# A change to a kernel

A Trainium2 kernel in raw Bass. Each change is traced through the code before it is run; then its result is given, and at the end why.

## The inputs

From the reference program:

~~~python
D_MODEL = 1024
BATCH = 1
SEQ = 512
DEPTH = 2
PLE_DIM = 256
HEAD_DIM = 64
SB_WIDTH = D_MODEL // 4
SB_HEADS = SB_WIDTH // HEAD_DIM
MLA_WIDTH = D_MODEL // 2
MLA_HEADS = MLA_WIDTH // HEAD_DIM
MLA_NOPE_DIM = 64
MLA_ROPE_DIM = 32
MLA_V_DIM = HEAD_DIM
MLA_Q_RANK = 384
MLA_KV_RANK = 256
CONV_WIDTH = D_MODEL // 4
CONV_K = 3
MIX_WIDTH = SB_WIDTH + MLA_WIDTH + CONV_WIDTH
IN_SIZES = (SB_WIDTH, SB_WIDTH, SB_WIDTH,
            MLA_Q_RANK, MLA_KV_RANK, MLA_ROPE_DIM,
            CONV_WIDTH, CONV_WIDTH, CONV_WIDTH)
IN_WIDTH = sum(IN_SIZES)
D_FF = 2816
Q_BLOCK = 128
ROPE_BASE = 10000.0
EPS = 1e-6
NEG_INF = -1e30
N_HEADS_A = 12
N_KV_A = 4
IDX_HEADS = 8
IDX_DIM = 64
IDX_ROPE_DIM = 32
TOPK_MAX = 256
DIL_PATTERNS = ((128, 1), (512, 4), (2048, 16))
HEADS_PER_DIL = 4
N_MEM_HEADS = 4
MEM_TOKENS = 256
D_FF_2 = ((8 * D_MODEL // 3 + 255) // 256) * 256
BLK = 128
ROPE_THETA = 10000.0
NEG = -1e30
A_IN = sum(A_SIZES)
B_IN = sum(B_SIZES)
def setup_inputs(seed=0):
    out = dict(first_inputs(seed))
    for name, value in second_inputs(seed + 1).items():
        if name != "x":
            out[name + "_2"] = value
    return out
def setup_inputs(seed=0):
    import zlib
    import numpy as np
    out = dict(_drawn_inputs(seed))
    spreads = {}
    factors = {'g_mla_q': 6.565,
     'g_mla_kv': 4.512,
     'g_ple_pre': 3.488,
     'l0_norm_mix_2': 7.922,
     'l0_norm_mem_2': 8.0,
     'l0_norm_ffn_2': 7.766,
     'l1_norm_mix_2': 8.0,
     'l1_norm_mem_2': 22.373,
     'l1_norm_ffn_2': 21.551}
    for name, (base, spread) in spreads.items():
        noise = np.random.default_rng([zlib.crc32(name.encode()), seed]).standard_normal(out[name].shape)
        drawn = base * np.exp(spread * noise) if base else spread * noise
        out[name] = __import__('jax').numpy.asarray(drawn.astype(out[name].dtype))
    for name, factor in factors.items():
        out[name] = (out[name] * factor).astype(out[name].dtype)
    return out
~~~

## The kernel

This version passes the check below. Parts that the changes do not touch are left out, as marked.

~~~python
from contextlib import ExitStack, contextmanager
from dataclasses import dataclass
import numpy as np
import concourse.bass as bass
from concourse import mybir
P = 128
D, S, DEPTH = 1024, 512, 2
KD = D // P
QB = S // P
PLE = 256
HD = 64
FF = 2816
# ... lines 13 to 26 left out
TILES = 8
# ... lines 28 to 38 left out
RING = 4
# ... lines 40 to 57 left out
LOG_EXP = "natural_log_exp_and_others"
# ... lines 59 to 76 left out
    def full(self, s, k=1):
        self.items[s.name] = self.items.get(s.name, 0) + k
        return self._value(s) + self.credit.get(s.name, 0)
# ... lines 80 to 98 left out
def program(nc, A, trips):
# ... lines 100 to 110 left out
    KB, LINE = 1024, 128
    X = sb("X", [P, KD, S])
# ... lines 113 to 119 left out
    YSS = sb("YSS", [P, S])
# ... lines 121 to 146 left out
    raw = [sb(f"raw{j}", [P, TILES * P], offset=o) for j, o in enumerate(slot_at)]
    WL = [sb(f"WL{j}", [P, TILES * P], F32R, offset=o) for j, o in enumerate(slot_at)]
    WH = [sb(f"WH{j}", [P, TILES * P], F32R, offset=o + 4 * KB) for j, o in enumerate(slot_at)]
# ... lines 150 to 201 left out
    PA, PB, PC, PD = (ctx.enter_context(nc.psum_tensor(f"ps{x}", [P, 2, S], F32)) for x in "ABCD")
# ... lines 203 to 205 left out
    def sem(name, start=0):
        credit[name] = start
        return ctx.enter_context(nc.semaphore(name))
    landed = [sem(f"w_landed{j}") for j in range(RING + 4)]
    a_in, c_in, b_in, a2_in, d_in, ac_in = map(sem, ("a_in", "c_in", "b_in", "a2_in", "d_in", "ac_in"))
    sum_ready, part_hi, part_lo, part_used = map(sem, ("sum_ready", "part_hi", "part_lo", "part_used"))
    seeded, left_read, quad_scaled, quad_silu, quad_done = map(sem, ("seeded", "left_read", "quad_scaled", "quad_silu", "quad_done"))
# ... lines 213 to 219 stand in the diff
    vec_in, cf_in, consts_in = sem("vec_in"), sem("cf_in"), sem("consts_in")
    consts_ok = sem("consts_ok")
    dve_step = sem("dve_step")
    act_step = sem("act_step")
    x_ready, x_held = sem("x_ready"), sem("x_held")
    hh_ready, hl_ready = sem("hh_ready"), sem("hl_ready")
# ... lines 226 to 231 left out
    half_out, half_sq, half_ms, half_ry = map(sem, ("half_out", "half_sq", "half_ms", "half_ry"))
    half_x, half_hh, half_hl = map(sem, ("half_x", "half_hh", "half_hl"))
    gs_ready, sg_ready, hidh_ready, hid_ready = map(sem, ("gs_ready", "sg_ready", "hidh_ready", "hid_ready"))
# ... lines 235 to 238 left out
    z_ready, zl_ready, zsp_ready, e_ready, w_ready = map(sem, ("z_ready", "zl_ready", "zsp_ready", "e_ready", "w_ready"))
# ... lines 240 to 247 left out
    s_ready, nm_ready, p_exp, p_norm, pt_ready, pv_done = map(sem, ("s_ready", "nm_ready", "p_exp", "p_norm", "pt_ready", "pv_done"))
# ... lines 249 to 252 left out
    xm_ready, x_got, x_taken, xd_ready, xe_ready = map(sem, ("xm_ready", "x_got", "x_taken", "xd_ready", "xe_ready"))
# ... lines 254 to 319 left out
    index_weight_bank = PB[:, 0]
    logit_bank = lambda i: (PB, PC)[i % 4 // 2][:, i % 2]
# ... lines 322 to 338 left out
        if b is None:
            return t[which][:, c], bank
        return t[which][:, c:c + 3, b * P:(b + 1) * P], bank[:, 0:3 * P].rearrange("p (c n) -> p c n", c=3)
    def ended_group(which, pairs_done):
        ends = [g[0] for g in out_groups(which)]
# ... lines 344 to 350 stand in the diff
        return (PA, PB)[(pair + (which == "mla")) % 2]
    def score_bank(which, i):
        return score_banks(which, i // 2)[:, i % 2]
    def probs(which, i):
        if which == "mem_dil":
# ... lines 356 to 393 left out
    PART_SLOTS = (8, 0, 1, 9, 2, 10, 3)
# ... lines 395 to 411 left out
    ple_bank = lambda g: (PC, PA, PB, PC)[g // 2][:, g % 2]
    gate_bank = lambda m: (PA[:, 0], PA[:, 1], PC[:, 0])[m % 3]
    up_bank = lambda m: (PB[:, 0], PB[:, 1], PC[:, 1])[m % 3]
    mix_bank = lambda p: (PB, PC)[p // 2][:, p % 2] if p < 4 else PA[:, p % 2]
    gate_square = lambda m: YSS[:] if m == 0 else SQ[:, 1] if m == KD - 1 else MS_X
# ... lines 417 to 420 left out
    sb_bank = lambda i: (PB, PA)[i // 2 % 2][:, i % 2, 0:sb_w(SB_UNITS[i][1])]
# ... lines 422 to 426 left out
    def _(sp):
        n = Counts(sp, credit, trips)
        turn = 0
        def load(j, lag, into=landed):
            v = n.room(piece_used)
            sp.wait_ge(piece_used, v + (AHEAD - lag))
            sp.dma_start(raw[j][:], A["w"][bass.ds(v - 1, 1)].rearrange("a p n -> p (a n)")).then_inc(into[j], 16)
        def ring(pieces, lag=RING):
            nonlocal turn
            for _ in range(pieces):
                load(turn % RING, lag)
                turn += 1
        def rounds(pieces):
            with n.loop(pieces // RING):
                ring(RING)
        def border():
            ring(RING)
            load(RING, RING + 1)
            load(RING + 1, RING + 2)
# ... lines 446 to 456 stand in the diff
                load(SPARE, 3)
                used = (2, 3, 5)
            else:
                ring(RING + 2)
                load(SPARE, RING)
# ... lines 462 to 464 left out
            a, c, b, a2 = (raw[slots[i]][:] for i in (0, 1, 3, 4))
            v = n.room(pair_index)
            sp.wait_ge(piece_used, plain + used[0])
            part(a, v, 0, a_in)
            sp.wait_ge(piece_used, plain + used[1])
            part(c, v, 1, c_in)
            sp.wait_ge(piece_used, plain + used[2])
# ... lines 472 to 474 left out
            with n.loop(PAIRS - 1):
                v = n.room(pair_index)
                sp.wait_ge(part_used, n.full(part_used))
                part(a, v, 0, a_in)
                sp.wait_ge(part_lo, n.full(part_lo, 4))
                n.full(part_lo, PRODUCTS - 4)
                part(DX, v, 2, d_in)
                sp.wait_ge(part_used, n.full(part_used))
                part(c, v, 1, c_in)
                sp.wait_ge(part_used, n.full(part_used, 2))
                part(b, v, 3, b_in)
                sp.wait_ge(part_used, n.full(part_used))
# ... lines 487 to 489 left out
            turn = 0
            for j, products in enumerate((2, 1, 2, 2)):
                sp.wait_ge(part_used, n.full(part_used, products))
                sp.nop(nofuse=True)
                load(j, RING, down_in)
# ... lines 495 to 502 stand in the diff
            rounds(KD)
            ffn()
            border()
        border()
        rounds(8)
        rounds(4 + KD)
        ffn(False)
        rounds(IN_DIL + 4 + KD // 2)
        ffn(False)
        for k in range(KD):
            sp.wait_ge(yb_ready, DEPTH * KD + k + 1)
            sp.dma_start(A["out"][k], Y[:, k]).then_inc(out_done, 16)
        sp.wait_ge(out_done, 16 * KD)
    @block.gpsimd
    def _(pool):
        n = Counts(pool, credit, trips)
        pool.memset(zero[:], 0.0).then_inc(w_hi, 1)
        pool.wait_ge(w_hi, n.full(w_hi))
        turn = 0
        def split(j, tiles):
            w = tiles * P
            pool.wait_ge(landed[j], n.full(landed[j], 16))
            pool.tensor_tensor(WH[j][:, 0:w], raw[j][:, 0:w], zero[:, 0:1].broadcast_to([P, w]), ALU.subtract).then_inc(w_hi, 1)
            pool.wait_ge(w_hi, n.full(w_hi))
            pool.tensor_tensor(WL[j][:, 0:w], raw[j][:, 0:w], WH[j][:, 0:w], ALU.subtract).then_inc(w_split, 1)
        def ring(pieces, tiles=TILES):
            nonlocal turn
            for _ in range(pieces):
                split(turn % RING, tiles)
                turn += 1
        def rounds(pieces, tiles=TILES):
            with n.loop(pieces // RING):
                ring(RING, tiles)
        def border():
            ring(RING)
            pool.wait_ge(hl_ready, n.full(hl_ready, 6))
            n.full(hl_ready, 2)
            split(RING, TILES)
            split(RING + 1, TILES)
        def add_to(slot, v, j, s):
            pool.dma_start(raw[slot][:], A["ws"][bass.ds((v - 1) * 4 + j, 1)].rearrange("a p n -> p (a n)"), accum_op=ALU.add).then_inc(s, 16)
        def sums(slots, first):
# ... lines 545 to 547 left out
            pool.tensor_tensor(raw[slots[1]][:], raw[slots[1]][:], DX, ALU.add).then_inc(sum_ready, 1)
            pool.wait_ge(sum_ready, n.full(sum_ready))
            if not first:
                pool.wait_ge(part_used, n.full(part_used, 3))
            pool.wait_ge(a_in, n.full(a_in, 16))
            pool.tensor_tensor(raw[slots[2]][:], raw[slots[1]][:], raw[slots[0]][:], ALU.add).then_inc(sum_ready, 1)
            pool.wait_ge(sum_ready, n.full(sum_ready))
            if not first:
                pool.wait_ge(part_used, n.full(part_used, 3))
                n.full(part_used)
            pool.wait_ge(b_in, n.full(b_in, 16))
            pool.tensor_tensor(raw[slots[5]][:], raw[slots[2]][:], raw[slots[3]][:], ALU.add).then_inc(sum_ready, 1)
            n.full(sum_ready)
# ... lines 561 to 571 stand in the diff
                split(SPARE + 1, TILES)
                split(RING - 1, TILES)
                split(SPARE, TILES)
                pool.wait_ge(piece_used, n.full(piece_used, 4))
                n.full(piece_used, FFN_PIECES - 4)
            else:
                n.full(hl_ready, KD)
                ring(RING + 2)
                split(SPARE, TILES)
                split(SPARE + 1, TILES)
                pool.wait_ge(piece_used, n.full(piece_used, 6))
                n.full(piece_used, FFN_PIECES - 6)
            sums(slots, True)
            with n.loop(PAIRS - 1):
# ... lines 586 to 593 stand in the diff
            rounds(KD)
            n.full(piece_used, IN_A + MH + KD)
            ffn()
            n.full(piece_used, 2 + KD)
            ring(RING)
            split(RING, TILES)
            split(RING + 1, TILES)
            n.full(hl_ready, KD)
            ring(RING)
        border()
        rounds(12)
        pool.wait_ge(ch_ready, n.now(ch_ready) + DEPTH * (KQ + KKV) + KD)
        for half in (slice(0, 4), slice(4, 8)):
            pool.tensor_tensor(NL[:, half], NRAW[:, half], NH[:, half], ALU.subtract).then_inc(cl_ready, 4)
        rounds(8)
        for j, pair in enumerate(pairs_of("dsa")):
# ... lines 610 to 614 left out
        ffn(False)
        n.full(hl_ready, KD)
        rounds(IN_DIL + 4 + KD // 2)
        n.full(piece_used, IN_DIL + 4 + KD // 2)
        ffn(False)
    @block.tensor
    def _(pe):
# ... lines 622 to 624 left out
        def next_slot():
            nonlocal taken
            taken += 1
            return (taken - 1) % RING
        def piece(slot, out, hi, lo, tiles, start=True, stop=True, cols=(0, P), first_tile=0, done=piece_used):
# ... lines 630 to 636 left out
        def chunk_high(slot, out, k, skip=False):
            w = slice(k * P, (k + 1) * P)
            pe.matmul(out, WH[slot][:, w], HH[:, k], start=k == 0, stop=False, skip_group_check=skip)
            pe.matmul(out, WL[slot][:, w], HH[:, k], start=False, stop=False, skip_group_check=skip)
        def chunk_low(slot, out, k, skip=False):
            mm = pe.matmul(out, WH[slot][:, k * P:(k + 1) * P], HL[:, k], start=False, stop=k == KD - 1, skip_group_check=skip)
            if k == KD - 1:
                mm.then_inc(piece_used, 1)
# ... lines 645 to 648 left out
        def first_four(outs, fill=0):
            four = [(next_slot(), out) for out in outs]
            keep_clock(outs[0], fill)
            def fourth(k):
                if k == 0:
                    pe.wait_ge(w_split, n.full(w_split))
# ... lines 655 to 657 left out
            pe.wait_ge(w_split, n.full(w_split, 3))
            for k in range(KD):
                pe.wait_ge(hh_ready, n.full(hh_ready))
# ... lines 661 to 664 left out
                pe.wait_ge(hl_ready, n.full(hl_ready))
# ... lines 666 to 672 left out
        def first_four_by_halves(outs):
# ... lines 674 to 676 left out
            def fourth(k):
                if k == 0:
                    pe.wait_ge(w_split, n.full(w_split))
                chunk_high(slot, out, k, True)
                chunk_low(slot, out, k, True)
            pe.wait_ge(w_split, n.full(w_split, 2))
# ... lines 683 to 688 left out
            pe.wait_ge(hh_ready, n.full(hh_ready))
# ... lines 690 to 692 left out
            pe.wait_ge(hl_ready, n.full(hl_ready))
            for s, o in two:
                chunk_low(s, o, 0, True)
            pe.wait_ge(hh_ready, n.full(hh_ready))
            for s, o in two:
                half_chunk(s, o, 1, 1)
            pe.wait_ge(w_split, n.full(w_split))
# ... lines 700 to 703 left out
            pe.wait_ge(hl_ready, n.full(hl_ready))
            for s, o in two + third:
                chunk_low(s, o, 1, True)
            for k in range(2, KD):
                pe.wait_ge(hh_ready, n.full(hh_ready))
                for s, o in two + third:
                    chunk_high(s, o, k, True)
                if k >= 4:
                    fourth(2 * k - 8)
                pe.wait_ge(hl_ready, n.full(hl_ready))
                for s, o in two + third:
                    chunk_low(s, o, k, True)
                if k >= 4:
                    fourth(2 * k - 7)
        def first_two_by_chunk(outs):
            two = [(next_slot(), out) for out in outs]
            pe.wait_ge(w_split, n.full(w_split, 2))
            for k in range(KD):
                pe.wait_ge(hh_ready, n.full(hh_ready))
                for slot, out in two:
                    chunk_high(slot, out, k)
                pe.wait_ge(hl_ready, n.full(hl_ready))
                for slot, out in two:
                    chunk_low(slot, out, k)
        def whole(out, slot=None):
            slot = next_slot() if slot is None else slot
            pe.wait_ge(w_split, n.full(w_split))
            piece(slot, out, HH, HL, KD)
        def whole_around_mean_square(out, slot):
            pe.wait_ge(w_split, n.full(w_split))
            piece(slot, out, HH, HL, KD // 2, stop=False, done=None)
            mean_square_x()
            piece(slot, out, HH[:, KD // 2:], HL[:, KD // 2:], KD // 2, start=False, first_tile=KD // 2)
        def mean_square_x():
            pe.wait_ge(cf_in, 16)
# ... lines 739 to 753 stand in the diff
                pe.wait_ge(part_lo, n.full(part_lo, 2 if i == 3 else 1))
            slot = slots[i]
            for half in range(2):
                o = out[:, tokens_of(half)]
                for k in range(HALF_K):
                    w = slice((half * HALF_K + k) * P, (half * HALF_K + k + 1) * P)
                    pe.matmul(o, WH[slot][:, w], hi[:, k], start=start and half == 0 and k == 0, stop=False, skip_group_check=True)
                    pe.matmul(o, WL[slot][:, w], hi[:, k], start=False, stop=False, skip_group_check=True)
                    mm = pe.matmul(o, WH[slot][:, w], lo[:, k], start=False, stop=half == 1 and k == HALF_K - 1, skip_group_check=True)
            mm.then_inc(part_used, 1)
        def pair(p, slots, first=False):
            def sums_split():
                if first:
# ... lines 767 to 770 left out
            product(0, slots, b0, True, HH[:, near, t0], HL[:, near, t0])
            sums_split()
            product(1, slots, b1, True, TH[0], TL[0])
            pe.wait_ge(seeded, n.full(seeded))
            sums_split()
            product(2, slots, b2, False, TH[1], TL[1])
            product(3, slots, b0, False, HH[:, far, t0], HL[:, far, t0])
            pe.wait_ge(seeded, n.full(seeded, 2))
            sums_split()
            product(4, slots, b2, False, TH[2], TL[2])
            product(5, slots, b3, False, HH[:, far, t1], HL[:, far, t1])
            pe.wait_ge(left_read, n.full(left_read))
            sums_split()
            product(6, slots, b2, False, TH[3], TL[3])
        def ffn(normed=True, first=False, after_heads=False, by_halves=False):
            nonlocal taken
            slots = PART_SLOTS
            assert taken % RING == 0
            if normed:
                outs = (gate_bank(0), up_bank(0), gate_bank(1), up_bank(1))
# ... lines 791 to 841 left out
            for m in range(KD):
# ... lines 843 to 845 left out
                if m >= EARLY_M + 2:
                    pe.wait_ge(out_free if normed else x_ready, room)
# ... lines 848 to 860 left out
        def half_piece(slot, half, hi, lo, order, start=True, stop=True, mean_square=False, late={}):
# ... lines 862 to 881 left out
        def embed_and_gates():
# ... lines 883 to 889 left out
            def third_gate(k):
                if k == 0:
                    pe.wait_ge(w_split, n.full(w_split))
# ... lines 893 to 898 left out
            pe.wait_ge(w_split, n.full(w_split, 2))
# ... lines 900 to 905 left out
            pe.wait_ge(w_split, n.full(w_split, 2))
            for k in range(KD):
                pe.wait_ge(hh_ready, n.full(hh_ready))
# ... lines 909 to 912 left out
                pe.wait_ge(hl_ready, n.full(hl_ready))
# ... lines 914 to 972 left out
        def stick_breaking_and_latent_heads():
# ... lines 974 to 1003 left out
            def latent_pieces(m):
# ... lines 1005 to 1011 left out
                pe.wait_ge(w_split, n.full(w_split))
# ... lines 1013 to 1052 left out
        def turn(which):
# ... lines 1054 to 1056 left out
        def rotate(ropes, first=0):
            for v, (src, rows, tab, perm) in enumerate(ropes):
                pe.wait_ge(rot_done, n.room(rot_done))
                pe.matmul(PC[0:rows, (first + v) % 2], cf[0:rows, perm:perm + rows], src[0:rows], start=True, stop=True).then_inc(rot_ready, 1)
# ... lines 1061 to 1197 left out
        def heads_piece(which, slot, out, first_tile=0, done=piece_used):
# ... lines 1199 to 1207 left out
        def out_projection(which, normed=True):
            pe.wait_ge(pt_done, n.now(pt_done))
            if not normed:
                with n.loop(KD // 4):
                    for j in range(4):
                        output_room(normed)
                        pe.wait_ge(w_split, n.full(w_split))
                        heads_piece(which, next_slot(), PC[:, j % 2])
                return
            for m in range(KD - 1):
                output_room(normed)
                pe.wait_ge(w_split, n.full(w_split))
                heads_piece(which, next_slot(), PC[:, m % 2])
            output_room(normed)
            pe.wait_ge(w_split, n.full(w_split))
# ... lines 1223 to 1228 left out
        def next_piece(p, between=()):
            pe.wait_ge(pj_done, n.room(pj_done))
            pe.wait_ge(w_split, n.full(w_split))
# ... lines 1232 to 1305 left out
        def memory_heads():
            pe.wait_ge(ch_ready, n.full(ch_ready, KD))
            pe.wait_ge(cl_ready, n.full(cl_ready, KD))
            for c in range(4):
                pe.wait_ge(pj_done, n.room(pj_done))
                pe.wait_ge(w_split, n.full(w_split))
                piece(next_slot(), PA[:, c % 2, 0:MEM], NH, NL, KD)
        for layer in range(DEPTH):
# ... lines 1314 to 1323 left out
            keep_clock(PA[:, 0], BORDER_FILL)
            mean_square_y()
            n.full(x_ready, KD)
        for kind in ("dsa", "dil"):
# ... lines 1328 to 1341 left out
            else:
                pe.wait_ge(pt_done, n.now(pt_done))
                for m in range(KD):
                    output_room(False)
                    if m % 2 == 0:
                        pe.wait_ge(w_split, n.full(w_split))
                        held = next_slot()
                    heads_piece("dil", held, PC[:, m % 2], 4 * (m % 2), piece_used if m % 2 else part_done)
            ffn(False)
        mean_square_x()
    @block.scalar
    def _(act):
        n = Counts(act, credit, trips)
        def load(dst, src, s):
            act.dma_start(dst, src).then_inc(s, 16)
# ... lines 1357 to 1363 stand in the diff
        def tables_for(what):
            act.nop(nofuse=True)
            if what == LOG_EXP:
                act.preload_act_table_set(what)
            else:
                act.preload_act_table(what)
# ... lines 1370 to 1373 left out
        def embed(m):
            done = piece_used if m % 4 == 3 else part_done
            act.wait_ge(done, n.full(done))
            act.activation(PROJ[:, m], em_bank(m), ACT.Copy).then_inc(em_done, 1)
        def full(k, gain):
            act.activation(BF[:, k], X[:, k], ACT.Copy, scale=gain(k)).then_inc(bf_ready, 1)
        def pre_norm(gain, embedding=False, plain=False, before_ffn=False, down_high=None):
            for k in range(KD):
# ... lines 1382 to 1384 left out
                if gain is not None:
                    act.activation(HH[:, k], X[:, k], ACT.Copy, scale=gain(k)).then_inc(hh_ready, 1)
                if plain and 3 <= k:
                    act.wait_ge(qs_taken, n.full(qs_taken))
                act.activation(x_square(k) if plain else Y[:, k], X[:, k], ACT.Square).then_inc(xs_ready, 1)
# ... lines 1390 to 1397 left out
        def input_norm(gain):
            for k in range(KD):
                if k % 2 == 0:
                    act.wait_ge(x_in[k // 2], 16)
                if k >= 4:
                    act.wait_ge(hl_ready, k - 3)
                act.activation(x_bank(k), X[:, k], ACT.Copy).then_inc(x_held, 1)
                act.activation(HH[:, k], X[:, k], ACT.Copy, scale=gain(k)).then_inc(hh_ready, 1)
            for k in range(KD):
                act.activation(Y[:, k], X[:, k], ACT.Square).then_inc(xs_ready, 1)
# ... lines 1408 to 1411 left out
        def residual_by_halves(gain, pieces, before_ffn=False):
            first, second = tokens_of(0), tokens_of(1)
            def high_half(k, tokens, s):
                act.activation(HH[:, k, tokens], X[:, k, tokens], ACT.Copy, scale=gain(k)).then_inc(s, 1)
            def square(k):
                act.activation(Y[:, k], X[:, k], ACT.Square).then_inc(xs_ready, 1)
# ... lines 1418 to 1421 left out
            act.activation(SQ[:, 1, second], LAST[1], ACT.Square).then_inc(ysq_ready, 1)
# ... lines 1423 to 1428 left out
            act.activation(Y[:, KD - 1, second], LAST[1], ACT.Copy).then_inc(out_free, 1)
# ... lines 1430 to 1433 left out
            for k in range(2, KD):
                act.wait_ge(x_ready, n.full(x_ready))
                act.activation(HH[:, k], X[:, k], ACT.Copy, scale=gain(k)).then_inc(hh_ready, 1)
# ... lines 1437 to 1458 left out
        def ffn(normed=True, layer=None):
            tables_for(ACT.Silu)
            slots = PART_SLOTS
# ... lines 1462 to 1464 left out
            def high(i):
# ... lines 1466 to 1470 left out
                act.activation(WH[slots[i]][:], DX if i == 6 else raw[slots[i]][:], ACT.Copy).then_inc(part_hi, 1)
# ... lines 1472 to 1475 left out
            def hidden_high(to):
                nonlocal hidden_made
                for t in range(hidden_made, to):
                    if t == 12:
                        act.wait_ge(quad_done, n.now(quad_done))
                    act.activation(HIDH[:, t], HID[:, t], ACT.Copy).then_inc(hidh_ready, 1)
                hidden_made = max(hidden_made, to)
            def down_high(to):
                nonlocal down_made
                for q in range(down_made, to):
                    j, w = q % RING, DOWN_TILES[q] * P
                    act.wait_ge(down_in[j], n.full(down_in[j], 16))
                    act.activation(WH[j][:, 0:w], raw[j][:, 0:w], ACT.Copy).then_inc(down_hi, 1)
                down_made = to
            def sums_high(i, made):
                act.wait_ge(tf_ready, n.now(tf_ready) + made)
                act.activation(TH[i][:], TF[i][:], ACT.Copy).then_inc(th_ready, 1)
            def pair(p, first=False, last=False):
                b0, b1, b2, b3 = pair_banks(p)
                if first:
                    act.wait_ge(piece_used, n.now(piece_used) + LAST_PLAIN_OF_RING(normed))
# ... lines 1497 to 1503 left out
                act.activation(b2, b0, ACT.Copy).then_inc(seeded, 1)
# ... lines 1505 to 1510 left out
                act.activation(DS[:], b1, ACT.Copy).then_inc(seeded, 1)
# ... lines 1512 to 1517 left out
                act.activation(b3, b2, ACT.Copy).then_inc(seeded, 1)
# ... lines 1519 to 1552 left out
            if layer is not None:
# ... lines 1554 to 1556 left out
                act.activation(PH[:], PRAW[:], ACT.Copy).then_inc(p_ready, 1)
# ... lines 1558 to 1580 left out
        def outputs(pieces, early_bank=None, down_high=None, by_halves=False):
            for m in range(KD):
# ... lines 1583 to 1599 left out
                act.activation(Y[:, m], bank, ACT.Copy).then_inc(out_free, 1)
# ... lines 1601 to 1603 left out
        def to_token(tokens, v):
# ... lines 1605 to 1607 left out
            act.activation(dst, bank, ACT.Copy).then_inc(vt_done, 1)
# ... lines 1609 to 1623 left out
        def dil_weigh():
            used_base, turns = n.now(pv_done), 0
            for j in range(len(DIL_PAIRS) + 2):
                if j < len(DIL_PAIRS):
                    if j >= 4:
                        act.wait_ge(pv_done, used_base + j - 3)
                    for g, m in groups(len(dil_turns(j))):
                        at = dil_turned_at(j, g)
                        act.wait_ge(pt_ready, n.full(pt_ready))
                        act.activation(PRT["dil"][:, at:at + m * P], dil_turn_bank(turns)[:, 0:m * P], ACT.Copy).then_inc(pt_done, 1)
                        turns += 1
                if j >= 2 and (j - 1) % 4 == 0:
                    c = (j - 2) // 4
                    act.wait_ge(pv_done, used_base + j - 1)
                    act.activation(OH["dil"][:, c], PD[:, c], ACT.Copy).then_inc(oh_ready, 1)
            n.full(pv_done, len(DIL_PAIRS))
        def stick_breaking():
# ... lines 1641 to 1654 left out
            for u in range(len(SB_PAIRS) + 1):
# ... lines 1656 to 1660 left out
                if u % 2 == 0 and u < MH:
                    act.wait_ge(vt_ready, n.full(vt_ready))
                    act.activation(v_list("mla")[u // 2][1], latent_value_bank(u // 2).rearrange("p (b c) -> p b c", c=P),
                                   ACT.Copy).then_inc(vt_done, 1)
        def last_sums():
            act.wait_ge(sbo_ready, n.full(sbo_ready))
            for c in range(2):
                act.activation(HH[:, c], PD[:, c], ACT.Copy).then_inc(oh_ready, 1)
            for c in range(2):
                act.wait_ge(cv_ready, n.full(cv_ready))
                act.activation(HH[:, 6 + c], T[:, c], ACT.Copy).then_inc(oh_ready, 1)
        def attend(which):
# ... lines 1673 to 1678 left out
            def exponentials(j):
                for x, row in enumerate(pairs[j]):
# ... lines 1681 to 1685 left out
            def copy_turned(j):
                nonlocal turns
                slots = turned_slots(which)
                if j >= slots:
                    act.wait_ge(pv_done, used_base + j - slots + 1)
                if which == "mla" and j == 1:
                    act.wait_ge(ol_ready, low_base + 4)
                for g, m in groups(pair_blocks(pairs[j])):
                    at = j % slots * 2 * S + g * P
                    act.wait_ge(pt_ready, n.full(pt_ready))
                    act.activation(PRT[which][:, at:at + m * P], PC[:, turns % 2, 0:m * P], ACT.Copy).then_inc(pt_done, 1)
                    turns += 1
            for j in range(len(pairs) + late + weighed_late):
# ... lines 1699 to 1705 left out
                    copy_turned(j - late)
                finished = j - late - weighed_late + 1
                group = ended_group(which, finished)
                if group is not None:
                    act.wait_ge(pv_done, used_base + finished)
# ... lines 1711 to 1716 stand in the diff
        for at_layer[0] in range(DEPTH):
            ffn()
            residual_by_halves(lambda k: v_col(V_PRE_MIX + k), 3)
            n.full(piece_used, IN_A)
            act.wait_ge(pj_done, n.full(pj_done, 6))
            squares([PROJ[:, C_CQ + c] for c in range(KQ)], MS_Y, QR, RY, extra=1.0)
            squares([PROJ[:, C_CQ + KQ + c] for c in range(KKV)], MS_X, KVR, YSS)
            for c in range(KQ + KKV):
                act.activation(CH[:, c], PROJ[:, C_CQ + c], ACT.Copy, scale=v_col(V_MQ + c)).then_inc(ch_ready, 1)
# ... lines 1726 to 1732 left out
            ffn(layer=at_layer[0])
            residual(lambda k: v_col(V_PRE_PLE + k), embedding=True)
            n.full(piece_used, KD)
            tables_for(ACT.Sigmoid)
# ... lines 1737 to 1748 left out
            tables_for(LOG_EXP)
            residual(lambda k: v_col(V_NEXT + k), before_ffn=at_layer[0] + 1 < DEPTH)
        for kind in ("dsa", "dil"):
# ... lines 1752 to 1759 left out
            def memory_high(k):
                gain = w_col((W_MEM0 if kind == "dsa" else W_MEM1) + k)
                if kind == "dsa":
                    act.activation(NRAW[:, k], NRAW[:, k], ACT.Copy, scale=gain).then_inc(act_step, 1)
                    act.wait_ge(act_step, n.full(act_step))
                    act.activation(NH[:, k], NRAW[:, k], ACT.Copy).then_inc(ch_ready, 1)
                else:
                    act.activation(NH[:, k], NRAW[:, k], ACT.Copy, scale=gain).then_inc(ch_ready, 1)
            if kind == "dsa":
                act.wait_ge(vt_ready, n.full(vt_ready))
                act.activation(WIT[:], index_weight_bank.rearrange("p (b c) -> p b c", c=P)[:, :, 0:IDXH],
                               ACT.Copy, scale=float(IDXH ** -0.5 * HD ** -0.5)).then_inc(vt_done, 1)
# ... lines 1772 to 1793 left out
    def _(dve):
# ... lines 1795 to 1803 left out
        def low_part(k, gain):
            dve.wait_ge(hh_ready, n.full(hh_ready))
            dve.scalar_tensor_tensor(out=HL[:, k], in0=X[:, k], scalar=gain(k), in1=HH[:, k],
                                     op0=ALU.mult, op1=ALU.subtract).then_inc(hl_ready, 1)
            n.full(hl_ready)
        def residual(post, gain):
            dve.wait_ge(ry_ready, n.full(ry_ready))
            for k in range(KD):
# ... lines 1812 to 1819 left out
                dve.tensor_tensor(X[:, k], X[:, k], MS_X, ALU.add).then_inc(x_ready, 1)
# ... lines 1821 to 1827 left out
        def residual_by_halves(post, gain, scratch):
# ... lines 1829 to 1833 left out
            def added(k, half, s):
                tokens = tokens_of(half)
                dve.wait_ge(dve_step, n.now(dve_step))
                dve.tensor_tensor(X[:, k, tokens], X[:, k, tokens], scratch[:, tokens], ALU.add).then_inc(s, 1)
                n.full(s)
            def low_half(half, made, s):
                tokens = tokens_of(half)
                dve.wait_ge(made, n.full(made))
                dve.scalar_tensor_tensor(out=HL[:, 0, tokens], in0=X[:, 0, tokens], scalar=gain(0), in1=HH[:, 0, tokens],
                                         op0=ALU.mult, op1=ALU.subtract).then_inc(s, 1)
# ... lines 1844 to 1860 left out
            for k in range(2, KD):
# ... lines 1862 to 1869 left out
                dve.tensor_tensor(X[:, k], X[:, k], scratch, ALU.add).then_inc(x_ready, 1)
# ... lines 1871 to 1887 left out
        def plain_residual(per, gain, early_bank=None, down_low=None):
# ... lines 1889 to 1904 left out
            for m in range(KD):
# ... lines 1906 to 1915 left out
                dve.tensor_tensor(X[:, m], X[:, m], bank, ALU.add).then_inc(x_ready, 1)
# ... lines 1917 to 1920 left out
        def add_squares(m):
            dve.wait_ge(ysq_ready, n.full(ysq_ready, 2 if m == 1 else 1))
            dve.tensor_tensor(YSS[:], SQ[:, 0] if m == 1 else YSS[:], SQ[:, m % 2], ALU.add).then_inc(yss_step, 1)
            dve.wait_ge(yss_step, n.full(yss_step))
        def ffn(normed=True, embedding=False):
            dve.wait_ge(rs_ready, n.full(rs_ready))
            slots = PART_SLOTS
# ... lines 1928 to 1949 left out
            def sums_low(i):
                dve.wait_ge(tf_ready, n.now(tf_ready))
                dve.wait_ge(th_ready, n.full(th_ready))
                dve.tensor_tensor(TL[i][:], TF[i][:], TH[i][:], ALU.subtract).then_inc(tl_ready, 1)
            def low(i):
# ... lines 1955 to 1957 left out
                dve.tensor_tensor(WL[slots[i]][:], DX if i == 6 else raw[slots[i]][:], WH[slots[i]][:], ALU.subtract).then_inc(part_lo, 1)
# ... lines 1959 to 2053 left out
            if embedding:
                dve.wait_ge(p_ready, n.full(p_ready))
                dve.tensor_tensor(PL[:], PRAW[:], PH[:], ALU.subtract).then_inc(p_ready, 1)
# ... lines 2057 to 2129 left out
        def low_of(src, c, which="mla"):
            dve.wait_ge(oh_ready, n.full(oh_ready))
            dve.tensor_tensor(OL[which][:, c], src, OH[which][:, c], ALU.subtract).then_inc(ol_ready, 1)
# ... lines 2133 to 2151 left out
        def turn(ropes, bank=None, first=0):
# ... lines 2153 to 2160 left out
        def latent_low(c):
            dve.wait_ge(ch_ready, n.full(ch_ready))
            dve.scalar_tensor_tensor(out=CL[:, c], in0=PROJ[:, C_CQ + c], scalar=v_col(V_MQ + c), in1=CH[:, c],
                                     op0=ALU.mult, op1=ALU.subtract).then_inc(cl_ready, 1)
        def attend(which, steps=None):
# ... lines 2166 to 2186 left out
            for j in range(len(pairs) + late + weighed_late):
# ... lines 2188 to 2198 left out
                if group is not None:
# ... lines 2200 to 2202 left out
                    dve.tensor_tensor(low, bank, high, ALU.subtract).then_inc(ol_ready, 1)
# ... lines 2204 to 2235 left out
        def dil_differences():
# ... lines 2237 to 2239 left out
            dve.tensor_tensor(XD[:, 1], XN[:], XT[:, :, 0], ALU.subtract).then_inc(xd_ready, 1)
# ... lines 2241 to 2279 left out
        def memory_low(kind, some=range(KD)):
            for k in some:
                dve.wait_ge(ch_ready, n.full(ch_ready))
                dve.scalar_tensor_tensor(out=NL[:, k], in0=NRAW[:, k], scalar=w_col((W_MEM0 if kind == "dsa" else W_MEM1) + k),
                                         in1=NH[:, k], op0=ALU.mult, op1=ALU.subtract).then_inc(cl_ready, 1)
        def take_memory(c):
# ... lines 2286 to 2288 left out
            dve.tensor_tensor(KVM[:, c], PA[:, c % 2, 0:MEM], YSS[:, 0:MEM], ALU.mult).then_inc(pj_done, 1)
# ... lines 2290 to 2318 left out
        def selection_steps(count):
            nonlocal selected
            for _ in range(min(count, len(SELECTION) - selected)):
                selection_step(*SELECTION[selected])
                selected += 1
        def angle(inv, tab, t):
            x, y = ARG[:, 0], ARG[:, 1]
            quarter, shift = ((0.25, np.pi / 2), (0.0, 0.0))[t]
            step(dve.tensor_scalar(x, POSF[:], w_col(W_INV + inv), None, ALU.mult))
            step(dve.tensor_scalar(y, x, 1.0 / TWO_PI, quarter, ALU.mult, ALU.add))
            step(dve.tensor_scalar(y, y, ROUND, None, ALU.add))
            step(dve.tensor_scalar(y, y, ROUND, None, ALU.subtract))
            for part in (PI_A, PI_B, PI_C):
                step(dve.scalar_tensor_tensor(out=x, in0=y, scalar=-part, in1=x, op0=ALU.mult, op1=ALU.add))
# ... lines 2333 to 2339 stand in the diff
            dve.wait_ge(hh_ready, n.full(hh_ready))
            dve.scalar_tensor_tensor(out=HL[:, k], in0=x_bank(k), scalar=w_col(W_FIRST + k), in1=HH[:, k],
                                     op0=ALU.mult, op1=ALU.subtract).then_inc(hl_ready, 1)
            n.full(hl_ready)
        sum_squares()
# ... lines 2345 to 2351 left out
        for layer in range(DEPTH):
            post = VALL[:, layer * NV:layer * NV + 2 * KD]
            step(dve.tensor_scalar(post, post, 0.5, None, ALU.mult))
        for at_layer[0] in range(DEPTH):
            ffn()
# ... lines 2357 to 2364 left out
            residual_by_halves(V_POST_MIX, lambda k: v_col(V_PRE2 + k), SCRATCH["ffn"])
            ffn(embedding=True)
# ... lines 2367 to 2372 left out
            for m in range(KD + 1):
# ... lines 2374 to 2383 left out
                if m >= 3:
                    dve.wait_ge(ysq_ready, n.full(ysq_ready, 2 if m == 3 else 1))
                    dve.tensor_tensor(YSS[:], YSS[:], gate_square(m - 2), ALU.add).then_inc(yss_step, 1)
# ... lines 2387 to 2489 left out
def weight_stream(a):
# ... lines 2491 to 2500 left out
    def ffn(gate, up, down):
        nonlocal ffns
        for m in range(PLAIN):
            put(tiles(gate, m))
            put(tiles(up, m))
        for p in range(PAIRS):
            m = PLAIN + p
            for j, (block, k) in enumerate(((m, 0), (m + PAIRS, 0), (m + PAIRS, HALF_K), (m, HALF_K))):
                for half, w in enumerate((gate, up)):
                    pairs[ffns, p, j, :, half * HALF_K:(half + 1) * HALF_K] = tiles(w, block)[:, k:k + HALF_K]
        ffns += 1
        early = [tiles(down, m) for m in range(EARLY_M)]
        for ks in [(0,)] + [(k, k + 1) for k in range(1, KF - 1, 2)] + [(KF - 1,)]:
            put(*[t[:, k:k + 1] for k in ks for t in early])
        for m in range(EARLY_M, KD):
            t = tiles(down, m)
            for q in range(3):
                put(t[:, 8 * q:8 * q + DOWN[q]])
# ... lines 2519 to 2596 left out
def build(nc, arrays, trips):
    A = {k: nc.dram_tensor(f"in_{k}", v.shape, mybir.dt.from_np(v.dtype), kind="ExternalInput").ap() for k, v in arrays.items()}
    A["out"] = nc.dram_tensor("out_0", (KD, P, S), F32, kind="ExternalOutput").ap()
# ... lines 2600 to 2605 left out
    for _ in range(2):
# ... lines 2607 to 2611 left out
~~~

## The check

Each version is built for the chip and then run in the instruction-level simulator with its race detector on. The run must end, and the outputs must be finite and agree with the reference within bounds. A version can fail by a data race, a semaphore race, a deadlock, NaN or inf, wrong values, a read of memory that it has not written, or a refusal by the build. The simulator fills memory that was never written with NaN and refuses most reads of bytes that still belong to an earlier tile.

## Change 1, to the kernel above

~~~diff
--- before.py
+++ after.py
@@ -213,7 +213,7 @@
     down_in = [sem(f"down_in{j}") for j in range(RING)]
     down_hi, down_lo = sem("down_hi"), sem("down_lo")
     bf_ready, tf_ready, th_ready, tl_ready = map(sem, ("bf_ready", "tf_ready", "th_ready", "tl_ready"))
-    w_hi = sem("w_hi")
+    w_hi, warm, first_hi, first_lo = map(sem, ("w_hi", "warm", "first_hi", "first_lo"))
     w_split = sem("w_split")
     piece_used = sem("piece_used", AHEAD)
     x_in = [sem(f"x_in{k}") for k in range(4)]
@@ -344,7 +344,7 @@
         return ends.index(pairs_done) if pairs_done in ends else None
     def ahead_of(which):
         return 2, 3, 1 if which == "mla" else 2
-    BORDER_FILL = 3 * S
+    BORDER_FILL, WARM = 3 * S, 4
     START_FILL = {"dsa": 2 * S}
     EXCHANGE_FILL = 2 * S
     def score_banks(which, pair):
@@ -446,11 +446,17 @@
             ring(RING, RING + 2)
         def part(to, v, j, s):
             sp.dma_start(to, A["ws"][bass.ds((v - 1) * 4 + j, 1)].rearrange("a p n -> p (a n)")).then_inc(s, 16)
-        def ffn(normed=True):
+        def ffn(normed=True, first=False):
             nonlocal turn
             slots = PART_SLOTS
             if normed:
-                ring(RING)
+                if first:
+                    ring(1)
+                    for k in (2, 6):
+                        sp.dma_start(X[:, k:k + 2], A["x"][:, k:k + 2]).then_inc(x_in[k // 2], 16)
+                    ring(RING - 1)
+                else:
+                    ring(RING)
                 load(SPARE, RING + 1)
                 load(SPARE + 1, RING + 2)
                 load(RING - 1, 3)
@@ -495,8 +501,8 @@
             with n.loop(DOWN_PIECES // RING - 1):
                 for j in range(RING):
                     load(j, RING, down_in)
-        for _ in range(DEPTH):
-            ffn()
+        for layer in range(DEPTH):
+            ffn(first=layer == 0)
             border()
             rounds(8)
             rounds(MH)
@@ -561,11 +567,14 @@
             pool.wait_ge(a2_in, n.full(a2_in, 16))
             add_to(slots[4], v, 1, ac_in)
             n.full(ac_in, 16)
-        def ffn(normed=True):
+        def ffn(normed=True, first=False):
             nonlocal turn
             slots = PART_SLOTS
             if normed:
-                ring(RING)
+                if first:
+                    n.full(landed[0], 16)
+                    turn = 1
+                ring(RING - turn)
                 pool.wait_ge(hl_ready, n.full(hl_ready, 6))
                 n.full(hl_ready, 2)
                 split(SPARE, TILES)
@@ -586,8 +595,8 @@
                 sums(slots, False)
             n.full(part_used, PRODUCTS)
             turn = 0
-        for _ in range(DEPTH):
-            ffn()
+        for layer in range(DEPTH):
+            ffn(first=layer == 0)
             border()
             rounds(12)
             rounds(MH, KQ + KKV)
@@ -739,15 +748,29 @@
             pe.wait_ge(xsum_ready, n.full(xsum_ready))
             pe.matmul(MS_X, onen, Y[:, 0], start=True, stop=True).then_inc(xms_ready, 1)
         def first_by_piece(outs):
-            for i, out in enumerate(outs):
-                slot = next_slot()
+            slots = [next_slot() for _ in outs]
+            def second(k):
+                if k == 0:
+                    pe.wait_ge(w_split, n.full(w_split))
+                chunk_high(slots[1], outs[1], k)
+                chunk_low(slots[1], outs[1], k)
+            pe.wait_ge(warm, 1)
+            for _ in range(WARM):
+                pe.matmul(PB[:, 1], YSS[:, 0:P], YSS[:], start=True, stop=True)
+            pe.wait_ge(first_lo, 1)
+            for k in range(KD):
+                pe.wait_ge(hh_ready, n.full(hh_ready))
+                chunk_high(slots[0], outs[0], k)
+                if k >= 3:
+                    second(k - 3)
+                pe.wait_ge(hl_ready, n.full(hl_ready))
+                chunk_low(slots[0], outs[0], k)
+            for k in range(KD - 3, KD):
+                second(k)
+            for slot, out in zip(slots[2:], outs[2:]):
                 pe.wait_ge(w_split, n.full(w_split))
                 for k in range(KD):
-                    if i == 0:
-                        pe.wait_ge(hh_ready, n.full(hh_ready))
                     chunk_high(slot, out, k)
-                    if i == 0:
-                        pe.wait_ge(hl_ready, n.full(hl_ready))
                     chunk_low(slot, out, k)
         def product(i, slots, out, start, hi, lo):
             if i != 6:
@@ -1357,7 +1380,7 @@
         act.sem_inc(out_free, 2)
         act.sem_inc(vt_done, 2)
         load(VALL[:], A["vec"], vec_in)
-        for k in range(0, KD, 2):
+        for k in (0, 4):
             load(X[:, k:k + 2], A["x"][:, k:k + 2], x_in[k // 2])
         load(cf[:], A["cf"], cf_in)
         load(MRAW[:], A["mask"], consts_in)
@@ -1711,6 +1734,9 @@
                     out, bank = heads_out(OH, PD[:, group % 2], which, group)
                     act.activation(out, bank, ACT.Copy).then_inc(oh_ready, 1)
             n.full(pv_done, len(pairs))
+        tables_for(LOG_EXP)
+        act.wait_ge(landed[0], n.full(landed[0], 16))
+        act.activation(WH[0][:], raw[0][:], ACT.Copy).then_inc(first_hi, 1)
         act.wait_ge(vec_in, 16)
         act.wait_ge(consts_ok, 1)
         input_norm(lambda k: w_col(W_FIRST + k))
@@ -2333,7 +2359,10 @@
             step(dve.tensor_scalar(x, x, float(shift), 3.14159250, ALU.add, ALU.min))
             dve.tensor_scalar(tab[:, t], x, -3.14159250, None, ALU.max).then_inc(tab_arg, 1)
             dve.wait_ge(tab_arg, n.full(tab_arg))
+        dve.memset(YSS[:], 0.0).then_inc(warm, 1)
         dve.memset(epsc[:], EPS).then_inc(consts_ok, 1)
+        dve.wait_ge(first_hi, 1)
+        dve.tensor_tensor(WL[0][:], raw[0][:], WH[0][:], ALU.subtract).then_inc(first_lo, 1)
         dve.wait_ge(vec_in, 16)
         for k in range(KD):
             dve.wait_ge(x_held, n.full(x_held))
~~~

### Trace

1. The hunks in order.
   - Semaphores `warm`, `first_hi`, `first_lo` are added, and constant `WARM` = 4.
   - SP `ffn` gains `first`: one load to slot 0, then X chunks 2:4 and 6:8 on `x_in[1]` and `x_in[3]`, then three loads. The layer loop passes `first=layer == 0`.
   - Pool `ffn` gains `first`: it counts `landed[0]`, sets `turn = 1`, and the common call becomes `ring(RING - turn)`. Its layer loop passes `first` too.
   - PE `first_by_piece` gets four warm matmuls into `PB[:, 1]`, a wait on `first_lo`, and slot 1 interleaved with slot 0.
   - ACT loads only X chunks 0:2 and 4:6, and writes `WH[0]` from `raw[0]`.
   - DVE clears `YSS` and writes `WL[0]`.

2. X loads. ACT issues k = 0 and 4 on `x_in[0]` and `x_in[2]`; SP issues k = 2 and 6 on `x_in[1]` and `x_in[3]`. `input_norm` waits `x_in[k // 2]` for 16 at k = 0, 2, 4, 6. Each semaphore gets one DMA, so 16 means that all of it landed. SP has only one load in front, and `piece_used` starts with credit `AHEAD`. This closes.

3. Slot 0. The load increments `landed[0]` by 16. ACT waits `n.full(landed[0], 16)`, its first count of that semaphore in the printed lines, then writes `WH[0]` and increments `first_hi`. DVE waits `first_hi`, then writes `WL[0]`. `raw[0]` and `WL[0]` share offset `o`, so the write replaces its own input. Can ACT still be reading `raw[0]`? `first_hi` is attached to the ACT instruction and comes at its completion, so no. The operation is elementwise over identical addresses. PE waits `first_lo`, which covers both halves. The operands are SBUF fp32 or F32R, legal on both engines.

4. Pool on the first call. `turn` starts at 0, `first` makes it 1, and `ring(RING - turn)` is `ring(3)`: splits of slots 1, 2, 3, with `turn` ending at 4. `w_split` gets 3 increments. PE waits once in `second(0)` for slot 1 and once each for slots 2 and 3. Three against three, so this closes.

5. The warm matmuls. DVE writes all of `YSS`, `[P, S]`, and increments `warm`; PE waits it. The product of zeros goes to `PB[:, 1]`, which is `up_bank(1)` and so `outs[3]`. PE later starts that bank with `start=k == 0`, and matmuls complete in program order. Could ACT's `x_bank(k)` be the same bank? The definition of `x_bank` is left out, so nothing is claimed from it.

6. The PE interleave. For k = 0..7 slot 0 takes its high and low parts; at k = 3..7 `second(0..4)` runs, and the tail runs `second(5..7)`. At k = 3 the low parts 0..2 have been waited for, and `second(0)` needs HL 0 only. At k = 7 `second(4)` needs HL 4, which is ready. Slot 0 ends with its `piece_used` increment first, then slot 1's. The two groups are in different banks, PA 0 and PB 0, so neither start clears the other's bits. This closes.

7. Now the common line on calls that are not first. Question: is `turn` 0 there, so that `ring(RING - turn)` still splits four pieces? At the end of `ffn` stands `turn = 0`. After layer 0's first call Pool runs `border()`, whose `ring(RING)` makes `turn` 4. `rounds(12)` runs `ring(RING)` as a loop body, so 8 when the body is traced once. `rounds(MH, KQ + KKV)` adds at least 4, giving 12, and `rounds(KD)` gives 16. Then comes `ffn()`.

8. Does anything reset `turn` before the call? `border`, `rounds`, `ring` and the head of `ffn` are all printed, and none does. The earlier code was indifferent, because `ring(RING)` uses `turn % RING`. Now the argument is 4 - 16 = -12, and `for _ in range(pieces)` runs zero times. Even if `n.loop` ran its body several times, `turn` would only be larger. In layer 1 the first call comes after `ring(RING)` twice: 4 - 8 = -4, again nothing. So each later normed `ffn` loses its splits of slots 0, 1, 2 and 3.

9. What follows in the second `ffn`. SP, whose branch keeps `ring(RING)`, still loads `raw[0]` to `raw[3]`, then `SPARE` and `SPARE + 1`. Pool skips to `pool.wait_ge(hl_ready, n.full(hl_ready, 6))`, then splits `SPARE` and `SPARE + 1`: `w_split` is base + 2. Next `split(RING - 1, TILES)` waits for 16 more on `landed[3]`, because its skipped split never counted the first load; that first load meets it, so base + 3.

10. PE meanwhile begins its first four pieces. `first_four_by_halves` waits `n.full(w_split, 2)`; `first_four` waits for 3. Both targets are reached by the splits of step 9, although those belong to other slots. The selecting line in PE's `ffn` is left out, but either form passes its wait and multiplies with `WH[0]` and `WL[0]`.

11. Is that read ordered after the load of slot 0? `WL[0]` is the memory of `raw[0]`, which SP's DMA writes. Among the printed lines only Pool's split of slot 0 would wait on this load's `landed[0]`, and that split is gone. Could the landing of `SPARE` stand for it, being issued later by SP? The Trainium skill's DMA page says that completion is not FIFO per issuing engine and that only the full semaphore count shows that all the data landed. So PE's read of `WL[0]` and the DMA write to `raw[0]` have no wait on `landed[0]` between them. The same holds for slot 1 and `landed[1]`. `WH[0]`, at `o + 4 * KB`, still holds an older piece's high part, so the values would be wrong as well.

12. Is there a hang in front of that read? Pool's `hl_ready` wait depends on DVE's low parts, which follow ACT's high parts; the printed waits there are on ACT and residual work, not on these PE pieces. After the read there is one: by halves, `fourth(0)` at k = 4 waits for a fourth `w_split`, Pool's next split is `SPARE` for its second load, and SP's `load(SPARE, 3)` waits on `piece_used`. In this group `chunk_low` raises `piece_used` only at k = KD - 1, so no piece has finished. PE would stop with `w_split` at base + 3. The supply is short by four in any case.

13. Weighing. The start-up code for layer 0 holds together as far as it is printed. The fault is `ring(RING - turn)` with `turn` at 16, met on every schedule in layer 0's second `ffn`. Its first consequence is PE reading slots 0 and 1, which alias the landing buffers, with no wait on `landed[0]` or `landed[1]`. The shortage of `w_split` then stops PE a few chunks later. With the race detector on, the unordered read should be met before the stop. If the detector took SP's transfers as ordered by their queue, the stop would be the report instead. The forecast is a data race, with deadlock as the nearest alternative.

Verdict before the run: it fails with a data race (chance of passing: 3 in 100).

### Result

The version read memory that it had not written, or went out of bounds.

~~~text
RuntimeError: Attempt to read data for sbuf tensor WL0_79 (id: 36) accessed memory that's potentially conflicting with
  - raw0_68 (line 110, 
~~~

## Trying a fix

Steps 7 to 11 found this fault: WL0_79 (id: 36) is WL[0], read by PE after Pool skipped split 0, and raw0_68 is the landing buffer sharing its offset. The message is cut after "line 110". Reducing `turn` modulo RING restores four splits.

~~~diff
--- before.py
+++ after.py
@@ -575,5 +575,5 @@
                     n.full(landed[0], 16)
                     turn = 1
-                ring(RING - turn)
+                ring(RING - turn % RING)
                 pool.wait_ge(hl_ready, n.full(hl_ready, 6))
                 n.full(hl_ready, 2)
~~~

On the first call `turn` is 1, so slots 1, 2 and 3 are split. On later normed calls `turn` is a multiple of RING, so four splits run from slot 0 and the `w_split` and `landed` counts match SP and PE again. No storage or semaphore is added. What remains is a second fault that the first one hid, such as a later write to YSS unordered against the warm matmuls, whose lines are partly left out. Chance of passing: 88 in 100.

The patched version passed the check.

The run confirms that with `ring(RING - turn % RING)` the whole check passes; the patched version was not run on a chip. The patch cures the fault, since slots 0 to 3 are split again in later normed calls, and it gives up no part of the change. It rests on `turn` being a multiple of RING at those calls, as the old `ring(RING)` did. The feared second fault on `YSS` did not show.

## Why change 1 failed

The rule that decides comes from the stated check: the simulator refuses most reads of bytes that still belong to another tile. Before the change, Pool's `ring(RING)` did not depend on the size of `turn`, so in each normed `ffn` the first piece landed in `raw[0]` was turned into `WL[0]` before PE read it. That the reader is PE in layer 0's second `ffn` is likely.

A chip would be harmed. By the code, PE would use unsplit weights as `WL[0]` beside a stale `WH[0]`, and then lack `w_split` increments.

The trace in hindsight. Steps 7 to 10 reach the real cause, and their counts hold: 16 and -12, then 8 and -4, and `w_split` at base + 3.

Step 13 went wrong: "the unordered read should be met before the stop." It weighed only a race against a deadlock and left out the ownership rule. Step 11 had already shown that `WL[0]` is the memory of `raw[0]` and that the split of slot 0 is gone; in the printed lines that split is what would write `WL[0]` for this piece. So the read fails even if the DMA landed long before and every access is ordered. The declarations `raw = [sb(` and `WL = [sb(`, both with `offset=o`, and the check's own sentence on bytes of an earlier tile showed this before the run.

The `landed[0]` wait of step 11 is missing, but no race was reported. The shortage in step 12 was not reached, since the refusal came first. Both come from the skipped splits, which the patched version restores.

To carry over. When a loop count is rewritten to use a running counter, evaluate it at every later call. If the skipped work converts an aliased buffer, ask which name last wrote those bytes, as well as whether the read is ordered.
